# A change to a kernel

A Trainium2 kernel in Tile. Each change is traced through the code before it is run; then its result is given, and at the end why.

## The inputs

From the reference program:

~~~python
D_MODEL = 1024
BATCH = 1
SEQ = 256
DEPTH = 2
GRID_W = 64
CTX_LEN = 256
EPS = 1e-6
MIX_WIDTH = D_MODEL
FOURIER_WIDTH = MIX_WIDTH // 4
N_FOURIER_HEADS = 4
FOURIER_HEAD_DIM = FOURIER_WIDTH // N_FOURIER_HEADS
POOL_WIDTH = MIX_WIDTH // 4
POOL_WINDOWS = (2, 4, 8, 16)
POOL_GROUP_DIM = POOL_WIDTH // len(POOL_WINDOWS)
ATTN_WIDTH = MIX_WIDTH // 2
HEAD_DIM = 128
N_Q_HEADS = ATTN_WIDTH // HEAD_DIM
N_KV_HEADS = 2
Q_PER_KV = N_Q_HEADS // N_KV_HEADS
KV_WIDTH = N_KV_HEADS * HEAD_DIM
ROPE_HALF = HEAD_DIM // 2
ROPE_THETA = 10000.0
Q_BLOCK = 128
F_OFF = 0
P_OFF = F_OFF + FOURIER_WIDTH
Q_OFF = P_OFF + POOL_WIDTH
K_OFF = Q_OFF + ATTN_WIDTH
V_OFF = K_OFF + KV_WIDTH
IN_WIDTH = V_OFF + KV_WIDTH
N_EXPERTS = 16
EC_CAPACITY_FACTOR = 2
EXPERT_FF = D_MODEL
CHUNK = 64
D_RWKV = D_MODEL // 2
RWKV_HEAD = 64
RWKV_HEADS = D_RWKV // RWKV_HEAD
LORA_W = 64
LORA_A = 64
LORA_V = 32
LORA_G = 160
RWKV_GN_EPS = 64e-5
D_MLSTM = D_MODEL // 2
MLSTM_HEADS = 4
CONV_W = 4
def setup_inputs(seed=0):
    out = dict(first_inputs(seed))
    for name, value in second_inputs(seed + 1).items():
        if name != "x":
            out[name + "_2"] = value
    return out
def setup_inputs(seed=0):
    import zlib
    import numpy as np
    out = dict(_drawn_inputs(seed))
    spreads = {}
    factors = {'norm1_g': 6.621,
     'norm2_g': 4.078,
     'q_norm_g': 8.0,
     'k_norm_g': 8.0,
     'rw_w_up_2': 3.898,
     'rw_a0_2': 3.094,
     'rw_k_k_2': 197.382,
     'rw_gn_w_2': 58.832,
     'rw_gn_b_2': 129.879,
     'vres_bias_2': 200.0,
     'ml_conv_b_2': 8.0,
     'ml_i_bias_2': 200.0,
     'ml_norm_w_2': 52.93,
     'ffn1_norm_2': 8.0,
     'rw_k_a_2': 3.926,
     'rw_r_k_2': 4.021,
     'vres_down_2': 8.0,
     'vres_up_2': 8.0,
     'ffn2_norm_2': 8.0}
    for name, (base, spread) in spreads.items():
        noise = np.random.default_rng([zlib.crc32(name.encode()), seed]).standard_normal(out[name].shape)
        drawn = base * np.exp(spread * noise) if base else spread * noise
        out[name] = __import__('jax').numpy.asarray(drawn.astype(out[name].dtype))
    for name, factor in factors.items():
        out[name] = (out[name] * factor).astype(out[name].dtype)
    return out
~~~

## The kernel

This version passes the check below. Parts that the changes do not touch are left out, as marked.

~~~python
from contextlib import ExitStack
import numpy as np
import concourse.bass as bass
import concourse.tile as tile
from concourse import mybir
F32 = mybir.dt.float32
F32R = mybir.dt.float32r
AF = mybir.ActivationFunctionType
ALU = mybir.AluOpType
AX = mybir.AxisListType
# ... lines 11 to 16 stand in the diff
FF = 2816
NFF = FF // 128
EPS = 1e-6
ZR = [12, 13, 14, 4, 5, 6, 7, 0, 1, 2, 3, 8, 9, 10, 11]
def plan():
    seq = []
    def ada(i, secs):
# ... lines 24 to 34 stand in the diff
    def moe(i):
        E = 2 if i == 0 else 4
        for g in range(16 // E):
            for m in ("g", "u", "d"):
# ... lines 39 to 51 stand in the diff
    for l in range(2):
        ffn(seq, l, 1)
        zmix(seq, l)
        ffn(seq, l, 2)
    tiles, cur, w = [], [], 0
    for n, (key, width) in enumerate(seq):
        if w + width > TILE_W or n == n_first:
            tiles.append(cur)
# ... lines 60 to 71 left out
def zmix(seq, l):
# ... lines 73 to 78 left out
    for b in range(8):
        seq.append((("br", l, b), 1024))
    for b in range(8):
        seq.append((("w2", l, b), 1024))
def _kbc(w):
    k, c = w.shape
    return w.reshape(k // 128, 128, c).transpose(1, 0, 2).reshape(128, -1)
def chunk(x, key):
    k = key[0]
# ... lines 88 to 93 stand in the diff
    if k == "fpv":
        _, i, kb = key
        w = x["w_in"][i][kb * 128:kb * 128 + 128]
        return np.concatenate([w[:, :512], w[:, 1280:1536]], axis=1)
    if k == "wo":
        _, i, b = key
# ... lines 100 to 106 stand in the diff
        c = u * FF + j * 128
        return _kbc(x[f"ffn{f}_w_in_2"][l][:, c:c + 128])
    if k == "fo":
        _, l, f, j = key
        return x[f"ffn{f}_w_out_2"][l][j * 128:j * 128 + 128, :]
    if k == "zr":
        _, l, b = key
# ... lines 114 to 123 left out
    if k == "zm":
        _, l, b = key
# ... lines 126 to 130 left out
    if k == "zg":
        _, l, b = key
        c = 1824 + 2056 + (b % 2) * 1024 + (b // 2) * 128
        return _kbc(x["w_in_2"][l][:, c:c + 128])
    if k == "br":
        _, l, b = key
# ... lines 137 to 139 left out
        _, l, b = key
        return _kbc(x["w_out_2"][l][:, b * 128:b * 128 + 128])
    raise KeyError(key)
def consts_first():
# ... lines 144 to 166 left out
    perm = np.zeros((128, 128))
    for d in range(128):
        if d % 64 < 32:
            perm[d + 32, d] = -1.0
        else:
            perm[d - 32, d] = 1.0
    c["perm"] = perm
    c["tri"] = np.concatenate([np.triu(np.ones((128, 128))), np.ones((128, 128)),
# ... lines 175 to 185 stand in the diff
    s0 = np.zeros((128, 8, 128))
    for g in range(8):
# ... lines 188 to 190 left out
    s1 = np.zeros((128, 4, 128))
# ... lines 192 to 196 left out
    bm = np.zeros((128, 512))
    bm[:16, :256] = 1
    bm[16:32, 256:] = 1
    if i == 0:
# ... lines 201 to 207 stand in the diff
        offs[k] = (n, v.shape[1])
        n += v.shape[1]
# ... lines 210 to 249 left out
    sm = np.ones((128, 256))
# ... lines 251 to 261 left out
    for hd in range(4):
# ... lines 263 to 296 left out
    def __init__(self, nc, w, tiles):
        self.nc, self.w, self.tiles = nc, w, tiles
        self.free, self.next, self.off = [], 0, 0
        self.at, self.left, self.buf = {}, {}, {}
        self.limit = len(tiles)
        self.extra = set()
    def add(self, bufs, extra=False):
        for b in bufs:
            self.free.append(b)
            if extra:
                self.extra.add(id(b))
        self.issue()
# ... lines 309 to 325 left out
    def get(self, key):
        return self.at[key]
    def done(self, key):
        n, b = self.buf.pop(key)
        del self.at[key]
        self.left[n] -= 1
        if not self.left[n]:
            self.free.append(b)
            self.issue()
class Bank:
    def __init__(self, bufs):
        self.free = list(bufs)
    def get(self):
        assert self.free, "no buffer left"
        return self.free.pop(0)
    def put(self, *ts):
        for t in ts:
            assert all(t is not f for f in self.free)
            self.free.append(t)
class Dense:
    def __init__(self, nc, st, whl, ahead=2, lag=1):
        self.nc, self.st, self.whl, self.ahead, self.lag = nc, st, whl, ahead, lag
        self.jobs, self.n, self.split_n = [], 0, 0
        self.split, self.evq, self.hooks, self.hold = {}, [], {}, False
    def add(self, jobs):
        self.jobs.extend(jobs)
    def do_split(self, n):
        nc = self.nc
        key = self.jobs[n][0]
# ... lines 355 to 360 left out
        self.split[n] = pair
# ... lines 362 to 364 left out
    def pump(self, k=None):
        stop = len(self.jobs) if k is None else min(len(self.jobs), self.n + k)
        while self.n < stop:
# ... lines 368 to 370 left out
            key, mm, ev = self.jobs[self.n]
# ... lines 372 to 383 left out
    def need(self, n):
        self.pump(max(0, n - self.n))
        self.flush(n)
def build(tc, ins, out, dbg=None, stop=None):
    nc = tc.nc
    V, A, G, PE = nc.vector, nc.scalar, nc.gpsimd, nc.tensor
    es = ExitStack()
    dbg = dbg or (lambda name, ap: None)
    def mm(o, lhsT, rhs, start=True, stop=True):
        PE.matmul(o, lhsT=lhsT, rhs=rhs, start=start, stop=stop, skip_group_check=True)
    def mm3(o, wh, wl, xh, xl, start, stop):
        mm(o, wh, xh, start, False)
        mm(o, wh, xl, False, False)
        mm(o, wl, xh, False, stop)
    def acopy(o, a):
        A.activation(o, a, AF.Copy)
    def tt(e, o, a, b, op):
# ... lines 401 to 410 stand in the diff
    V.memset(onecol, 2.0 ** -15)
# ... lines 412 to 439 stand in the diff
        A.activation(a[:, :n], r, AF.Sqrt)
        V.reciprocal(a[:, :n], a[:, :n])
        tt(V, b[:, :n], a[:, :n], a[:, :n], ALU.mult)
        tt(V, b[:, :n], b[:, :n], r, ALU.mult)
        V.tensor_scalar(b[:, :n], b[:, :n], -0.5, 1.5, op0=ALU.mult, op1=ALU.add)
        tt(V, r, a[:, :n], b[:, :n], ALU.mult)
        rcol.put(a, b)
    sm = Bank([per.tile([128, 512], F32, name=f"sm{i}") for i in range(4)])
    rcol = Bank([per.tile([128, 32], F32, name=f"rc{i}") for i in range(8)])
    fb = ExitStack()
    fbp = fb.enter_context(tc.tile_pool(name="fbp", bufs=1))
    cf_off, cf_n = pack_consts(consts_first())
    cf = fbp.tile([128, cf_n], F32, name="cf")
    C = {k: cf[:, o:o + n] for k, (o, n) in cf_off.items()}
    kf_n = ins["cols1"].shape[1]
    kf = fbp.tile([128, kf_n], F32, name="kf")
    K = {k: kf[:, o:o + n] for k, (o, n) in ins["cols1_off"].items()}
    sw = fbp.tile([128, ins["small1"].shape[1]], F32, name="sw")
# ... lines 458 to 520 stand in the diff
                    for n in range(3)])
        xh = mp.tile([128, 8, 512], F32R, name="xh")
# ... lines 523 to 568 stand in the diff
        vs = S.get()
        vt = [vs[:, n * 256:n * 256 + 256] for n in range(4)]
        pf, pv = [], []
        def fpv_job(kb):
            def run(wh, wl):
                if kb == 0:
                    pf.extend(PS.get() for _ in range(ntb))
                    pv.extend(PS.get() for _ in range(2))
                for tb in range(4):
                    t = slice(tb * 128, tb * 128 + 128)
                    a, b = xh[:, kb, t], xl[:, kb, t]
                    pvv = pv[tb // 2][:, (tb % 2) * 256:(tb % 2) * 256 + 256]
                    first = kb == 0
                    for n, (l, w) in enumerate(((a, wh), (a, wl), (b, wh))):
                        if tb < ntb:
# ... lines 584 to 640 stand in the diff
                p = PS.get()
                for b in range(2):
                    mm(p, fp[2 * s + b][:, cb * 128:cb * 128 + 128], C["dft"][:, b * 512:b * 512 + 512], b == 0, b == 1)
                (V.tensor_copy if cb else acopy)(a[:, cb * 512:cb * 512 + 512], p)
# ... lines 645 to 647 left out
            for cb in range(2):
                o = p[:, cb * 256:cb * 256 + 256]
                mm(o, C["bdc"], a[:, cb * 512:cb * 512 + 256], True, False)
                mm(o, C["bds"], a[:, cb * 512 + 256:cb * 512 + 512], False, True)
# ... lines 652 to 655 left out
            for ob in range(2):
                for cb in range(2):
# ... lines 658 to 666 stand in the diff
                for b in range(2):
                    mm(o, fp[2 * s + b][:, 256 + g * 64:320 + g * 64],
                       C["pool"][:, (b * 4 + g) * 256:(b * 4 + g) * 256 + 256], b == 0, b == 1)
            d = sm.get()
            acopy(d, p)
# ... lines 672 to 675 left out
            sm.put(d)
            d = sm.get()
# ... lines 678 to 725 stand in the diff
                p = box["p"] = PS.get()
                for kb in range(8):
                    c = slice(kb * 128, kb * 128 + 128)
                    mm3(p[:, :nx], wh[:, c], wl[:, c], xh[:, kb, :nx], xl[:, kb, :nx], kb == 0, kb == 7)
            def ev():
                p = box["p"]
                for r in range(nx // 256):
# ... lines 733 to 746 stand in the diff
        R = 32 * NS
        NG = 16 // E
# ... lines 749 to 751 left out
        mp = me.enter_context(tc.tile_pool(name=f"moe{i}", bufs=1))
        S = Bank([mp.tile([128, 1024], F32, name=f"m{n}") for n in range(4 * NBT + 3)])
# ... lines 754 to 758 left out
        aff = mp.tile([128, 2, NS, 16], F32, name="aff")
        cm_off, cm_n = pack_consts(consts_moe(i))
# ... lines 761 to 768 stand in the diff
            ys = [yp[n // 2][:, (n % 2) * 512:(n % 2) * 512 + Tn] for n in range(4)]
# ... lines 770 to 775 stand in the diff
            for tb in range(2 * NS):
                p = PS.get()
                for k4 in range(4):
                    PE.transpose(p[:, k4 * 128:k4 * 128 + 128], ys[k4][:, tb * 128:tb * 128 + 128], ident)
                c = slice(half * 512, half * 512 + 512)
                A.activation(H[tb][0][:, c], p, AF.Copy)
                tt(V, H[tb][1][:, c], p, H[tb][0][:, c].bitcast(F32), ALU.subtract)
# ... lines 783 to 814 left out
        V.tensor_scalar(wT, wT, 0.0, None, op0=ALU.is_lt)
# ... lines 816 to 849 left out
        def gather(bt):
            w = 512 // NS
            xs = [S.get() for _ in range(4)]
            for kb in range(8):
# ... lines 854 to 861 left out
                dst = xs[kb // 2][:, (kb % 2) * 512:(kb % 2) * 512 + 512]
                e = V.tensor_copy if kb % 2 else acopy
# ... lines 864 to 870 stand in the diff
                o = (kb % 2) * 512 + ((g * E + el) % EB) * R
                return xs[kb // 2][:, o:o + R]
            res = []
            for m in ("g", "u"):
                ps = [PS.get(), PS.get()]
                for kb in range(8):
                    for hf in range(2):
                        for el in range(E):
# ... lines 879 to 899 left out
            at = S.get()
            for hf in range(2):
                p = PS.get()
                for k4 in range(4):
                    kb = hf * 4 + k4
                    PE.transpose(p[:, k4 * 128:k4 * 128 + 128], a[:, kb * 128:kb * 128 + 128], ident)
                (V.tensor_copy if hf else acopy)(at[:, hf * 512:hf * 512 + 512], p)
                PS.put(p)
# ... lines 908 to 921 stand in the diff
            S.put(at)
            for kb in range(8):
                p = PS.get()
                mm(p[:, :Tn], y[:, kb * 128:kb * 128 + 128], oht[:, :Tn])
                for r in range(NS):
# ... lines 927 to 946 stand in the diff
    fb.close()
    if stop in ("mix0", "mix1", "moe0", "moe1"):
        es.close()
        return
    second(locals())
    es.close()
# ... lines 953 to 959 stand in the diff
        offs, n = pack_consts(d) if d is not None else (ins[name + "_off"], ins[name].shape[1])
        t = sb.tile([128, n], F32, name=name)
        nc.gpsimd.dma_start(t, ins[name])
        return {k: t[:, o:o + w] for k, (o, w) in offs.items()}
    K = packed("cols2", None)
    C = packed("c2", consts_second())
# ... lines 966 to 969 left out
    S = Bank([sb.tile([128, 1024], F32, name=f"t{n}") for n in range(NSLOT)])
# ... lines 971 to 977 left out
    dn = Dense(nc, st, whl)
    def v4(t):
        return t.rearrange("p (a b) -> p a b", b=256)
    def split(o, src):
        A.activation(o[0], src, AF.Copy)
        tt(V, o[1], src, o[0].bitcast(F32), ALU.subtract)
    rbs = Bank([sb.tile([128, 256], F32, name=f"rb{n}") for n in range(1)])
    class Rms:
        def __init__(self):
            self.p = PS.get()
        def square(self, kb):
            s = self.s = sm.get()
            if kb % 2:
                tt(G, s[:, :256], hx[:, kb], hx[:, kb], ALU.mult)
            else:
                A.activation(s[:, :256], hx[:, kb], AF.Square)
            j = kb % 4
            mm(self.p[32 * j:32 * j + 32, :256], env["mean32"], s[:, :256], kb < 4, kb >= 4)
            sm.put(s)
# ... lines 997 to 1023 left out
        dn.hold = True
# ... lines 1025 to 1030 left out
        dn.hooks[n] = first
        dn.hooks[n + 1] = rms.tokens
        dn.hooks[n + 2] = last
    def block(o, wh, wl, x, start=True):
        for kb in range(8):
# ... lines 1036 to 1048 left out
            def ev():
                p = box["p"]
                a = sm.get()
                tt(V, v4(a), v4(p), rms.rb.rearrange("p (o t) -> p o t", o=1).to_broadcast([128, 2, 256]), ALU.mult)
                PS.put(p)
                b = sm.get()
                A.activation(b[:, 0:256], a[:, 0:256], AF.Silu)
                tt(G, b[:, 0:256], b[:, 0:256], a[:, 256:512], ALU.mult)
                n = 6 + j % 2
                split((P2[0][:, n], P2[1][:, n]), b[:, 0:256])
                sm.put(a, b)
                act[j] = (P2[0][:, n], P2[1][:, n])
            return [(("fi", l, f, j, 0), run_g, None), (("fi", l, f, j, 1), run_u, ev)]
        def out_job(j):
            def run(wh, wl):
                th, tl = act[j]
                for b in range(8):
                    c = slice(b * 128, b * 128 + 128)
                    mm3(po[b // 2][:, (b % 2) * 256:(b % 2) * 256 + 256], wh[:, c], wl[:, c], th, tl,
                        j == 0 and b % 2 == 0, j == NFF - 1)
# ... lines 1069 to 1088 left out
        X = S.get()
        r, k, v = S.get(), S.get(), S.get()
        q2, k2, v2, o2 = {}, {}, {}, {}
# ... lines 1092 to 1095 left out
            def run(wh, wl):
                box["p"] = PS.get()
                block(box["p"][:, 0:256], wh, wl, P2)
# ... lines 1099 to 1165 left out
            def run(wh, wl):
                box["p"] = PS.get()
                block(box["p"][:, 0:256], wh, wl, P2)
            def ev():
                if b % 8 == 0:
                    gate.append((S.get(), S.get()))
                g = gate[b // 8][b % 2]
                o = v4(g)[:, b % 8 // 2]
                tt(V, o, box["p"][:, 0:256], rms.rb, ALU.mult)
                PS.put(box["p"])
                A.activation(o, o, AF.Sigmoid)
            return (("zg", l, b), run, ev)
        n0 = dn.n
        dn.add([zr_job(b) for b in ZR])
        dn.add([zm_job(b) for b in range(16)])
        dn.add([zg_job(b) for b in range(16)])
# ... lines 1182 to 1621 left out
            def run(wh, wl):
                p = box["p"] = PS.get()
                for m in range(2):
                    for kb in range(4):
                        c = slice(m * 512 + kb * 128, m * 512 + kb * 128 + 128)
                        mm3(p[:, m * 256:m * 256 + 256], wh[:, c], wl[:, c], Q2[0][:, 4 * m + kb], Q2[1][:, 4 * m + kb],
                            m == 0 and kb == 0, kb == 3)
# ... lines 1629 to 1643 left out
            def run(wh, wl):
                box["p"] = PS.get()
                block(box["p"][:, 0:256], wh, wl, P2)
            def ev():
                tt(V, hx[:, b], box["p"][:, 0:256], hx[:, b], ALU.add)
                PS.put(box["p"])
                after(b)
            return (("w2", l, b), run, ev)
        n1 = dn.n
        dn.add([br_job(b) for b in range(8)])
        dn.add([w2_job(b) for b in range(8)])
# ... lines 1655 to 1658 left out
    for kb in range(8):
# ... lines 1660 to 1669 left out
    for kb in range(8):
# ... lines 1671 to 1673 left out
    rb = rms.rb
    for tb in range(2):
        o = S.get()
        for half in range(2):
# ... lines 1678 to 1689 left out
def layout(x):
    arr = {}
    tiles = plan()
    arr["xT"] = np.ascontiguousarray(_kbc(x["x"][0].T).reshape(128, 8, 256))
    arr["cT"] = np.ascontiguousarray(_kbc(x["ctx"][0].T).reshape(128, 8, 256))
    offs = {}
    for name, d in (("cf", consts_first()), ("cm0", consts_moe(0)), ("cm1", consts_moe(1)), ("cols1", cols_first(x)),
                    ("c2", consts_second()), ("cols2", cols_second(x)), ("small1", small_first(x))):
        offs[name], _ = pack_consts(d)
# ... lines 1699 to 1705 stand in the diff
    for t in tiles:
        tw = t[-1][1] + t[-1][2]
        v = w[o:o + 128 * tw].reshape(128, tw)
        for key, c, cw in t:
            v[:, c:c + cw] = chunk(x, key)
        o += 128 * tw
    arr["w"] = w
    return arr, offs
_NAMES = ["xT", "cT", "cf", "cm0", "cm1", "cols1", "c2", "cols2", "small1", "lora0", "lora1", "ident", "w"]
def kernel(**inputs):
    import concourse.bacc as bacc
    from concourse.bass_utils import run_bass_kernel_spmd
    arr, offs = layout({k: np.asarray(v) for k, v in inputs.items()})
    nc = bacc.Bacc("TRN2", target_bir_lowering=False, num_devices=1)
    ins, feed = {}, {}
    for n in _NAMES:
        feed[f"in_{n}_dram"] = arr[n]
        ins[n] = nc.dram_tensor(f"in_{n}_dram", arr[n].shape, F32, kind="ExternalInput").ap()
# ... lines 1724 to 1730 left out
~~~

## The check

Each version is built for the chip and then run in the instruction-level simulator with its race detector on. The run must end, and the outputs must be finite and agree with the reference within bounds. A version can fail by a data race, a semaphore race, a deadlock, NaN or inf, wrong values, a read of memory that it has not written, or a refusal by the build. The simulator fills memory that was never written with NaN and refuses most reads of bytes that still belong to an earlier tile. Tile gives a tile its slot at its first write; tiles of one tag take their slots in the order in which the code first writes them, while other ready work may be reordered; a deadlock over slots is found when the kernel is built.

## Change 1, to the kernel above

~~~diff
--- before.py
+++ after.py
@@ -11,6 +11,7 @@
 PSUM = bass.MemoryType.PSUM
 D = 1024
 T = 256
+QKO = [4, 5, 0, 1, 2, 3]
 NSLOT = 18
 START2 = 18
 TILE_W = 3072
@@ -24,11 +25,15 @@
         for s in secs:
             for kb in range(8):
                 seq.append((("ada", i, s, kb), 1024))
+    def ada01(i):
+        for hf in range(2):
+            for kb in range(8):
+                seq.append((("ad0", i, hf, kb), 1024))
     def win(i):
-        for b in range(6):
-            seq.append((("qk", i, b), 1024))
         for kb in range(8):
             seq.append((("fpv", i, kb), 768))
+        for b in QKO:
+            seq.append((("qk", i, b), 1024))
     def wout(i):
         for b in range(8):
             seq.append((("wo", i, b), 1024))
@@ -39,13 +44,14 @@
                 for kb in range(8):
                     for e in range(E):
                         seq.append((("moe", i, m, g * E + e, kb), 1024))
-    ada(0, (0, 1))
+    ada01(0)
     win(0)
     ada(0, (2, 3, 4, 5))
     wout(0)
-    ada(1, range(6))
+    ada01(1)
     moe(0)
     win(1)
+    ada(1, (2, 3, 4, 5))
     wout(1)
     moe(1)
     n_first = len(seq)
@@ -88,6 +94,10 @@
     if k == "ada":
         _, i, s, kb = key
         return x["ada_w"][i, kb * 128:kb * 128 + 128, s * 1024:s * 1024 + 1024]
+    if k == "ad0":
+        _, i, hf, kb = key
+        w = x["ada_w"][i, kb * 128:kb * 128 + 128]
+        return np.concatenate([w[:, hf * 512:hf * 512 + 512], w[:, 1024 + hf * 512:1536 + hf * 512]], 1)
     if k == "qk":
         _, i, b = key
         return _kbc(x["w_in"][i][:, 512 + b * 128:640 + b * 128])
@@ -100,7 +110,11 @@
         return _kbc(x["w_out"][i][:, b * 128:b * 128 + 128])
     if k == "moe":
         _, i, m, e, kb = key
-        w = x[{"g": "w_gate", "u": "w_up", "d": "w_down"}[m]]
+        if m == "d":
+            hf, k2 = divmod(kb, 4)
+            w = x["w_down"][i, e, k2 * 256:k2 * 256 + 256, hf * 512:hf * 512 + 512]
+            return _kbc(w)
+        w = x[{"g": "w_gate", "u": "w_up"}[m]]
         return w[i, e, kb * 128:kb * 128 + 128, :]
     if k == "fi":
         _, l, f, j, u = key
@@ -175,11 +189,6 @@
                                np.zeros((128, 128)), np.triu(np.ones((128, 128)))], 1)
     c["iota"] = np.tile(np.arange(1, 33), (128, 1))
     c["jcol"] = (np.arange(128) % 32 + 1)[:, None]
-    sa = np.zeros((128, 4))
-    for hf in range(2):
-        for r in range(2):
-            sa[32 * hf + r, hf * 2 + r] = sa[64 + 32 * hf + r, hf * 2 + r] = 1
-    c["sela"] = sa
     return {k: np.ascontiguousarray(v, dtype=np.float32) for k, v in c.items()}
 def consts_moe(i):
     c = {}
@@ -201,7 +210,11 @@
         c["blk"] = bm
     return {k: np.ascontiguousarray(v, dtype=np.float32) for k, v in c.items()}
 def consts_common():
-    return {"ident": np.eye(128, dtype=np.float32)}
+    sa = np.zeros((128, 4), np.float32)
+    for hf in range(2):
+        for r in range(2):
+            sa[32 * hf + r, hf * 2 + r] = sa[64 + 32 * hf + r, hf * 2 + r] = 1
+    return np.concatenate([np.eye(128, dtype=np.float32), sa], 1)
 def pack_consts(d):
     offs, n = {}, 0
     for k, v in d.items():
@@ -401,10 +414,10 @@
         e.tensor_tensor(o, a, b, op=op)
     per = es.enter_context(tc.tile_pool(name="per", bufs=1))
     psp = es.enter_context(tc.tile_pool(name="psp", bufs=1, space=PSUM))
-    pass
     PS = Bank([psp.tile([128, 512], F32, name=f"ps{i}") for i in range(8)])
-    ident = per.tile([128, 128], F32, name="ident")
-    nc.sync.dma_start(ident, ins["ident"])
+    common = per.tile([128, 132], F32, name="common")
+    nc.sync.dma_start(common, ins["ident"])
+    ident, sela = common[:, 0:128], common[:, 128:132]
     mean32 = per.tile([128, 32], F32, name="mean32")
     V.memset(mean32, 1.0)
     onecol = per.tile([128, 1], F32, name="onecol")
@@ -412,28 +425,37 @@
     h = per.tile([128, 8, 512], F32, name="h")
     st = Stream(nc, ins["w"], plan())
     ring = [per.tile([128, TILE_W], F32, name=f"ring{i}") for i in range(3)]
-    def rms_bcast(sq, Tn):
-        p = PS.get()
-        for kb in range(8):
-            j = kb % 4
-            mm(p[32 * j:32 * j + 32, :Tn], mean32, sq(kb), kb < 4, kb >= 4)
-        s4 = sm.get()
-        V.tensor_copy(s4[:, :Tn], p[:, :Tn])
-        PS.put(p)
-        nb = Tn // 128
-        p = PS.get()
-        for b in range(nb):
-            mm(p[:, b:b + 1], s4[:, b * 128:b * 128 + 128], onecol)
-        r = rcol.get()
-        V.tensor_scalar(r[:, :nb], p[:, :nb], EPS, None, op0=ALU.add)
-        PS.put(p)
-        sm.put(s4)
-        rsqrt(r[:, :nb])
-        p = PS.get()
-        for b in range(nb):
-            mm(p[:, b * 128:b * 128 + 128], r[:, b:b + 1].to_broadcast([128, 128]), ident)
-        rcol.put(r)
-        return p
+    class Stats:
+        def __init__(self, Tn):
+            self.Tn, self.p = Tn, PS.get()
+        def square(self, kb):
+            Tn, j = self.Tn, kb % 4
+            s = sm.get()
+            if kb % 2:
+                tt(V, s[:, :Tn], h[:, kb, :Tn], h[:, kb, :Tn], ALU.mult)
+            else:
+                A.activation(s[:, :Tn], h[:, kb, :Tn], AF.Square)
+            mm(self.p[32 * j:32 * j + 32, :Tn], mean32, s[:, :Tn], kb < 4, kb >= 4)
+            sm.put(s)
+        def finish(self):
+            Tn = self.Tn
+            s4 = sm.get()
+            V.tensor_copy(s4[:, :Tn], self.p[:, :Tn])
+            PS.put(self.p)
+            nb = Tn // 128
+            p = PS.get()
+            for b in range(nb):
+                mm(p[:, b:b + 1], s4[:, b * 128:b * 128 + 128], onecol)
+            r = rcol.get()
+            V.tensor_scalar(r[:, :nb], p[:, :nb], EPS, None, op0=ALU.add)
+            PS.put(p)
+            sm.put(s4)
+            rsqrt(r[:, :nb])
+            p = PS.get()
+            for b in range(nb):
+                mm(p[:, b * 128:b * 128 + 128], r[:, b:b + 1].to_broadcast([128, 128]), ident)
+            rcol.put(r)
+            return p
     def rsqrt(r):
         n = r.shape[-1]
         a, b = rcol.get(), rcol.get()
@@ -458,63 +480,83 @@
     W = {k: sw[:, o:o + n] for k, (o, n) in ins["small1_off"].items()}
     nc.sync.dma_start(kf, ins["cols1"])
     st.limit = next(n for n, t in enumerate(st.tiles) if t[0][0][0] == "fi")
+    nc.sync.dma_start(h[:, :, 0:256], ins["xT"])
+    nc.sync.dma_start(h[:, :, 256:512], ins["cT"])
     st.add(ring)
-    nc.scalar.dma_start(h[:, :, 0:256], ins["xT"])
-    nc.scalar.dma_start(h[:, :, 256:512], ins["cT"])
-    nc.scalar.dma_start(cf, ins["cf"])
-    nc.scalar.dma_start(sw, ins["small1"])
     xring = [fbp.tile([128, TILE_W], F32, name=f"xring{i}") for i in range(2)]
     st.add(xring, extra=True)
+    nc.gpsimd.dma_start(sw, ins["small1"])
     sil = fbp.tile([128, 8, 32], F32, name="sil")
     V.memset(sil, 0.0)
     A.activation(sil[:, :, 0:2], K["c"].rearrange("p (k r) -> p k r", r=2), AF.Silu)
     mods = [fbp.tile([128, 6, 8, 2], F32, name=f"mods{i}") for i in range(2)]
-    gs = fbp.tile([128, 8, 2], F32, name="gs")
-    def ada_chunk(i, s, kb, p):
-        key = ("ada", i, s, kb)
-        w = st.get(key)
-        for hf in range(2):
-            j = 2 * (kb % 2) + hf
-            mm(p[32 * j:32 * j + 32, :], sil[:, kb, :], w[:, hf * 512:hf * 512 + 512], kb < 2, kb >= 6)
-        st.done(key)
-    def ada_end(i, s, p):
+    gs = [fbp.tile([128, 8, 2], F32, name=f"gs{i}") for i in range(2)]
+    def ada_units(i, secs):
+        box = {}
+        def step(s, kb):
+            def run():
+                if kb == 0:
+                    box["p"] = PS.get()
+                p = box["p"]
+                key = ("ada", i, s, kb)
+                w = st.get(key)
+                for hf in range(2):
+                    j = 2 * (kb % 2) + hf
+                    mm(p[32 * j:32 * j + 32, :], sil[:, kb, :], w[:, hf * 512:hf * 512 + 512], kb < 2, kb >= 6)
+                st.done(key)
+                if kb == 7:
+                    p = ada_turn(p)
+                    tt(V, mods[i][:, s].rearrange("p (h f) r -> p h f r", h=2),
+                       p[:, :16].rearrange("p (f h r) -> p h f r", f=4, h=2),
+                       K["ada_b", i][:, s * 8:s * 8 + 8].rearrange("p (h f o) -> p h f o", h=2, o=1).to_broadcast([128, 2, 4, 2]),
+                       ALU.add)
+                    PS.put(p)
+            return run
+        return [step(s, kb) for s in secs for kb in range(8)]
+    def ada_turn(p):
         a = sm.get()
         V.tensor_copy(a, p)
         PS.put(p)
         p = PS.get()
         for f in range(4):
-            mm(p[:, f * 4:f * 4 + 4], a[:, f * 128:f * 128 + 128], C["sela"])
+            mm(p[:, f * 4:f * 4 + 4], a[:, f * 128:f * 128 + 128], sela)
         sm.put(a)
-        tt(V, mods[i][:, s].rearrange("p (h f) r -> p h f r", h=2),
-           p[:, :16].rearrange("p (f h r) -> p h f r", f=4, h=2),
-           K["ada_b", i][:, s * 8:s * 8 + 8].rearrange("p (h f o) -> p h f o", h=2, o=1).to_broadcast([128, 2, 4, 2]),
-           ALU.add)
-        PS.put(p)
-    def ada_sec(i, s):
-        p = PS.get()
-        for kb in range(8):
-            ada_chunk(i, s, kb, p)
-        ada_end(i, s, p)
-    def gains(i, n, s):
-        V.scalar_tensor_tensor(gs, mods[i][:, s], 1.0, K[n, i].rearrange("p (k o) -> p k o", o=1).to_broadcast([128, 8, 2]),
+        return p
+    def ada_first(i, hf):
+        def step(kb):
+            def run():
+                if kb == 0:
+                    box["p"] = PS.get()
+                p = box["p"]
+                key = ("ad0", i, hf, kb)
+                w = st.get(key)
+                for s in range(2):
+                    j = 2 * (kb % 2) + s
+                    mm(p[32 * j:32 * j + 32, :], sil[:, kb, :], w[:, s * 512:s * 512 + 512], kb < 2, kb >= 6)
+                st.done(key)
+                if kb == 7:
+                    p = ada_turn(p)
+                    b = K["ada_b", i][:, 0:16].rearrange("p (s f o) -> p s f o", s=2, o=1)[:, :, hf * 4:hf * 4 + 4]
+                    for s in range(2):
+                        tt(V, mods[i][:, s, hf * 4:hf * 4 + 4, :],
+                           p[:, :16].rearrange("p (f s r) -> p s f r", f=4, s=2)[:, s],
+                           b[:, s].to_broadcast([128, 4, 2]), ALU.add)
+                    PS.put(p)
+            return run
+        box = {}
+        return [step(kb) for kb in range(8)]
+    def gains(i, n, s, half=None):
+        k = slice(0, 8) if half is None else slice(half * 4, half * 4 + 4)
+        n_ = 8 if half is None else 4
+        V.scalar_tensor_tensor(gs[n == "n2"][:, k], mods[i][:, s, k], 1.0,
+                               K[n, i][:, k].rearrange("p (k o) -> p k o", o=1).to_broadcast([128, n_, 2]),
                                op0=ALU.add, op1=ALU.mult)
-    def squares(Tn):
-        def sq(kb):
-            s = sm.get()
-            if kb % 2:
-                tt(V, s[:, :Tn], h[:, kb, :Tn], h[:, kb, :Tn], ALU.mult)
-            else:
-                A.activation(s[:, :Tn], h[:, kb, :Tn], AF.Square)
-            sm.put(s)
-            return s[:, :Tn]
-        return sq
     def modulated(y, kb, rb, i, sh, Tn):
         for r in range(Tn // 256):
             c = slice(r * 256, r * 256 + 256)
-            V.scalar_tensor_tensor(y[:, c], h[:, kb, c], gs[:, kb, r:r + 1], rb[:, c], op0=ALU.mult, op1=ALU.mult)
+            V.scalar_tensor_tensor(y[:, c], h[:, kb, c], gs[1][:, kb, r:r + 1], rb[:, c], op0=ALU.mult, op1=ALU.mult)
             A.activation(y[:, c], y[:, c], AF.Identity, bias=mods[i][:, sh, kb, r:r + 1])
-    def mixing(i):
-        TB = 4
+    def mixing(i, stats):
         mx = ExitStack()
         mp = mx.enter_context(tc.tile_pool(name=f"mix{i}", bufs=1))
         whl = Bank([(mp.tile([128, 1024], F32R, name=f"wh{n}"), mp.tile([128, 1024], F32R, name=f"wl{n}"))
@@ -523,46 +565,11 @@
         xl = mp.tile([128, 8, 512], F32R, name="xl")
         S = Bank([mp.tile([128, 1024], F32, name=f"s{n}") for n in range(8)])
         dn = Dense(nc, st, whl)
-        def split(e, o, src):
+        nx = 512 if i == 0 else 256
+        ns = nx // 256
+        def split(o, src):
             A.activation(o[0], src, AF.Copy)
             tt(V, o[1], src, o[0].bitcast(F32), ALU.subtract)
-        if i == 0:
-            ada_sec(0, 0)
-            ada_sec(0, 1)
-        gains(i, "n1", 1)
-        rb = rms_bcast(squares(512), 512)
-        for kb in range(8):
-            y = sm.get()
-            modulated(y, kb, rb, i, 0, 512)
-            split(None, (xh[:, kb], xl[:, kb]), y)
-            sm.put(y)
-        PS.put(rb)
-        Q = [S.get(), S.get()]
-        Q = [Q[n // 2][:, (n % 2) * 512:(n % 2) * 512 + 512] for n in range(4)]
-        kk_ = S.get()
-        Kt = [kk_[:, 0:512], kk_[:, 512:1024]]
-        nx = 512 if i == 0 else 256
-        ms = PS.get()
-        def qk_job(b):
-            n = nx if b < 4 else 512
-            box = {}
-            def run(wh, wl):
-                p = box["p"] = PS.get()
-                for kb in range(8):
-                    c = slice(kb * 128, kb * 128 + 128)
-                    mm3(p[:, :n], wh[:, c], wl[:, c], xh[:, kb, :n], xl[:, kb, :n], kb == 0, kb == 7)
-            def ev():
-                p = box["p"]
-                dst = Q[b] if b < 4 else Kt[b - 4]
-                V.tensor_copy(dst[:, :n], p[:, :n])
-                s = sm.get()
-                A.activation(s[:, :n], p[:, :n], AF.Square)
-                PS.put(p)
-                for tb in range(n // 128):
-                    mm(ms[:, b * 4 + tb:b * 4 + tb + 1], s[:, tb * 128:tb * 128 + 128], onecol)
-                sm.put(s)
-            return (("qk", i, b), run, ev)
-        dn.add([qk_job(b) for b in range(6)])
         ntb = 4 if i == 0 else 2
         fps = [S.get() for _ in range(ntb // 2)]
         fp = [fps[n // 2][:, (n % 2) * 512:(n % 2) * 512 + 512] for n in range(ntb)]
@@ -584,57 +591,90 @@
                             mm(pf[tb], l, w[:, 0:512], first and n == 0, kb == 7 and n == 2)
                         mm(pvv, l, w[:, 512:768], first and n == 0 and tb % 2 == 0, kb == 7 and n == 2)
             def ev():
-                if kb < 7:
-                    return
                 for tb in range(ntb):
                     (A.activation(fp[tb], pf[tb], AF.Copy) if tb % 2 else V.tensor_copy(fp[tb], pf[tb]))
                 for tb in range(4):
                     A.activation(vt[tb], pv[tb // 2][:, (tb % 2) * 256:(tb % 2) * 256 + 256], AF.Copy)
                 PS.put(*pf, *pv)
-            return (("fpv", i, kb), run, ev)
+            return (("fpv", i, kb), run, ev if kb == 7 else None)
+        Q = [S.get(), S.get()]
+        Q = [Q[n // 2][:, (n % 2) * 512:(n % 2) * 512 + 512] for n in range(4)]
+        kk_ = S.get()
+        Kt = [kk_[:, 0:512], kk_[:, 512:1024]]
+        rq = {}
+        def qk_job(b):
+            n = nx if b < 4 else 512
+            nb = n // 128
+            box = {}
+            def run(wh, wl):
+                p = box["p"] = PS.get()
+                for kb in range(8):
+                    c = slice(kb * 128, kb * 128 + 128)
+                    mm3(p[:, :n], wh[:, c], wl[:, c], xh[:, kb, :n], xl[:, kb, :n], kb == 0, kb == 7)
+            def ev():
+                p = box["p"]
+                q = (Q[b] if b < 4 else Kt[b - 4])
+                V.tensor_copy(q[:, :n], p[:, :n])
+                s = sm.get()
+                A.activation(s[:, :n], p[:, :n], AF.Square)
+                PS.put(p)
+                p = PS.get()
+                for tb in range(nb):
+                    mm(p[:, tb:tb + 1], s[:, tb * 128:tb * 128 + 128], onecol)
+                r = rq[b] = rcol.get()
+                V.tensor_scalar(r[:, :nb], p[:, :nb], 256.0, EPS, op0=ALU.mult, op1=ALU.add)
+                PS.put(p)
+                rsqrt(r[:, :nb])
+                g = K["qg" if b < 4 else "kg", i]
+                pg = perms[b >= 4]
+                p = PS.get()
+                mm(p[:, :256], pg, q[:, :256])
+                V.scalar_tensor_tensor(s[:, :256], q[:, :256], g, C["cos"], op0=ALU.mult, op1=ALU.mult)
+                tt(V, s[:, 256:512], p[:, :256], C["sin"], ALU.mult)
+                tt(G, q[:, :256], s[:, 0:256], s[:, 256:512], ALU.add)
+                if n == 512:
+                    A.activation(q[:, 256:512], q[:, 256:512], AF.Copy, scale=g)
+                sm.put(s)
+                PS.put(p)
+                if b >= 4:
+                    p = PS.get()
+                    for tb in range(4):
+                        mm(p[:, tb * 128:tb * 128 + 128], r[:, tb:tb + 1].to_broadcast([128, 128]), ident)
+                    tt(V, q, p, q, ALU.mult)
+                    PS.put(p)
+                    rcol.put(r)
+                else:
+                    V.tensor_scalar(r[:, :nb], r[:, :nb], 128.0 ** -0.5, None, op0=ALU.mult)
+            return (("qk", i, b), run, ev)
         dn.add([fpv_job(kb) for kb in range(8)])
-        dn.need(6)
-        rq = rcol.get()
-        nq = 24
-        V.memset(rq, 1.0)
-        if i == 0:
-            V.tensor_scalar(rq[:, :24], ms[:, :24], 256.0, EPS, op0=ALU.mult, op1=ALU.add)
-        else:
-            V.tensor_scalar(rq[:, :16].rearrange("p (a b) -> p a b", b=4)[:, :, 0:2],
-                            ms[:, :16].rearrange("p (a b) -> p a b", b=4)[:, :, 0:2], 256.0, EPS, op0=ALU.mult, op1=ALU.add)
-            V.tensor_scalar(rq[:, 16:24], ms[:, 16:24], 256.0, EPS, op0=ALU.mult, op1=ALU.add)
-        PS.put(ms)
-        rsqrt(rq[:, :nq])
-        dn.pump(2)
-        pg = sm.get()
-        V.tensor_scalar(pg[:, 0:128], C["perm"], K["qg", i], None, op0=ALU.mult)
-        V.tensor_scalar(pg[:, 128:256], C["perm"], K["kg", i], None, op0=ALU.mult)
-        for b in range(6):
-            q = Q[b] if b < 4 else Kt[b - 4]
-            g = K["qg" if b < 4 else "kg", i]
-            p = PS.get()
-            mm(p[:, :256], pg[:, 0:128] if b < 4 else pg[:, 128:256], q[:, :256])
-            t1, t2 = sm.get(), None
-            V.scalar_tensor_tensor(t1[:, :256], q[:, :256], g, C["cos"], op0=ALU.mult, op1=ALU.mult)
-            tt(V, t1[:, 256:512], p[:, :256], C["sin"], ALU.mult)
-            tt(G, q[:, :256], t1[:, 0:256], t1[:, 256:512], ALU.add)
-            if b >= 4 or i == 0:
-                A.activation(q[:, 256:512], q[:, 256:512], AF.Copy, scale=g)
-            sm.put(t1)
-            PS.put(p)
-            if b >= 4:
-                p = PS.get()
-                for tb in range(4):
-                    c = b * 4 + tb
-                    mm(p[:, tb * 128:tb * 128 + 128], rq[:, c:c + 1].to_broadcast([128, 128]), ident)
-                tt(V, q, p, q, ALU.mult)
-                PS.put(p)
+        dn.add([qk_job(b) for b in QKO])
+        rb = stats.finish()
+        for kb in range(8):
+            if kb % 4 == 0:
+                if i == 0:
+                    for u in ada_first(0, kb // 4):
+                        u()
+                gains(i, "n1", 1, kb // 4)
+            y = sm.get()
+            for r in range(2):
+                c = slice(r * 256, r * 256 + 256)
+                sh = mods[i][:, 0, kb, r:r + 1]
+                V.scalar_tensor_tensor(y[:, c], h[:, kb, c], gs[0][:, kb, r:r + 1], rb[:, c], op0=ALU.mult, op1=ALU.mult)
+                A.activation(xh[:, kb, c], y[:, c], AF.Identity, bias=sh)
+                (G if r else V).scalar_tensor_tensor(xl[:, kb, c], y[:, c], sh, xh[:, kb, c].bitcast(F32),
+                                                     op0=ALU.add, op1=ALU.subtract)
+            sm.put(y)
+            if i == 0 and kb == 0:
+                nc.gpsimd.dma_start(cf, ins["cf"])
             dn.pump(1)
-        sm.put(pg)
-        V.tensor_scalar(rq[:, :16], rq[:, :16], 128.0 ** -0.5, None, op0=ALU.mult)
+        PS.put(rb)
+        pgt = sm.get()
+        perms = [pgt[:, 0:128], pgt[:, 128:256]]
+        for n in range(2):
+            V.tensor_scalar(perms[n], C["perm"], K[("qg", "kg")[n], i], None, op0=ALU.mult)
         dn.pump()
-        dbg(f"fp{i}", fp[0])
-        for s in range(2 if i == 0 else 1):
+        sm.put(pgt)
+        def fourier(s):
             c = slice(s * 256, s * 256 + 256)
             a = S.get()
             for cb in range(2):
@@ -658,9 +698,10 @@
                     mm(p[:, ob * 256:ob * 256 + 256], W["wf", i][:, cb * 256 + ob * 128:cb * 256 + ob * 128 + 128],
                        f[:, cb * 256:cb * 256 + 256], cb == 0, cb == 1)
             sm.put(f)
-            p3 = p.rearrange("p (a b) -> p a b", a=2)
-            split(None, (xh[:, 0:2, c], xl[:, 0:2, c]), p3)
+            split((xh[:, 0:2, c], xl[:, 0:2, c]), p.rearrange("p (a b) -> p a b", a=2))
             PS.put(p)
+        def pool(s):
+            c = slice(s * 256, s * 256 + 256)
             p = PS.get()
             for g in range(4):
                 o = p[64 * (g % 2):64 * (g % 2) + 64, g // 2 * 256:g // 2 * 256 + 256]
@@ -678,48 +719,58 @@
             for g in range(2):
                 V.tensor_scalar(d[:, g * 256:g * 256 + 256], p[:, g * 256:g * 256 + 256], K["ps", i][:, g:g + 1], None, op0=ALU.mult)
             PS.put(p)
-            split(None, (xh[:, 2:4, c], xl[:, 2:4, c]), d.rearrange("p (a b) -> p a b", a=2))
+            split((xh[:, 2:4, c], xl[:, 2:4, c]), d.rearrange("p (a b) -> p a b", a=2))
             sm.put(d)
+        def attention(s, hd):
+            nk = 512 if s == 0 else 256
+            nb = nk // 128
+            kv = hd // 2
+            pT = S.get()
+            for tb in range(2):
+                tg = 2 * s + tb
+                p = PS.get()
+                mm(p[:, :nk], Q[hd][:, tg * 128:tg * 128 + 128], Kt[kv][:, 512 - nk:512])
+                sc = rq[hd][:, tg:tg + 1]
+                m = rcol.get()
+                V.reduce_max(m[:, 0:1], p[:, :nk], axis=AX.X)
+                V.tensor_scalar(m[:, 1:2], m[:, 0:1], sc, -1.0, op0=ALU.mult, op1=ALU.mult)
+                e = sm.get()
+                A.activation(e[:, :nk], p[:, :nk], AF.Exp, bias=m[:, 1:2], scale=sc, accum_out=m[:, 2:3])
+                PS.put(p)
+                V.reciprocal(m[:, 3:4], m[:, 2:3])
+                V.tensor_scalar(e[:, :nk], e[:, :nk], m[:, 3:4], None, op0=ALU.mult)
+                rcol.put(m)
+                p = PS.get()
+                for b in range(nb):
+                    PE.transpose(p[:, b * 128:b * 128 + 128], e[:, b * 128:b * 128 + 128], ident)
+                sm.put(e)
+                acopy(pT.rearrange("p (b t) -> p b t", t=256)[:, :nb, tb * 128:tb * 128 + 128],
+                      p[:, :nk].rearrange("p (b t) -> p b t", t=128))
+                PS.put(p)
+            p = PS.get()
+            for b in range(nb):
+                vb = vt[b + 4 - nb]
+                mm(p[:, :256], vb[:, kv * 128:kv * 128 + 128], pT[:, b * 256:b * 256 + 256], b == 0, b == nb - 1)
+            S.put(pT)
+            c = slice(s * 256, s * 256 + 256)
+            split((xh[:, 4 + hd, c], xl[:, 4 + hd, c]), p[:, :256])
+            PS.put(p)
+        units = []
+        for s in range(ns):
+            for hd in range(4):
+                units.append(lambda s=s, hd=hd: attention(s, hd))
+                if hd in (0, 2):
+                    units.append(lambda s=s, f=(fourier, pool)[hd // 2]: f(s))
+        fill = ada_units(i, (2, 3, 4, 5))
+        for n, u in enumerate(units):
+            u()
+            for f in fill[len(fill) * n // len(units):len(fill) * (n + 1) // len(units)]:
+                f()
+        for b in range(4):
+            rcol.put(rq[b])
         S.put(*fps)
-        for s in range(2 if i == 0 else 1):
-            ns = 512 if s == 0 else 256
-            for hd in range(4):
-                kv = hd // 2
-                pT = S.get()
-                for tb in range(2):
-                    tg = 2 * s + tb
-                    p = PS.get()
-                    mm(p[:, :ns], Q[hd][:, tg * 128:tg * 128 + 128], Kt[kv][:, 512 - ns if s else 0:512])
-                    sc = rq[:, hd * 4 + tg:hd * 4 + tg + 1]
-                    m = rcol.get()
-                    V.reduce_max(m[:, 0:1], p[:, :ns], axis=AX.X)
-                    V.tensor_scalar(m[:, 1:2], m[:, 0:1], sc, -1.0, op0=ALU.mult, op1=ALU.mult)
-                    e = sm.get()
-                    A.activation(e[:, :ns], p[:, :ns], AF.Exp, bias=m[:, 1:2], scale=sc, accum_out=m[:, 2:3])
-                    PS.put(p)
-                    V.reciprocal(m[:, 3:4], m[:, 2:3])
-                    V.tensor_scalar(e[:, :ns], e[:, :ns], m[:, 3:4], None, op0=ALU.mult)
-                    rcol.put(m)
-                    p = PS.get()
-                    for b in range(ns // 128):
-                        PE.transpose(p[:, b * 128:b * 128 + 128], e[:, b * 128:b * 128 + 128], ident)
-                    sm.put(e)
-                    acopy(pT.rearrange("p (b t) -> p b t", t=256)[:, :ns // 128, tb * 128:tb * 128 + 128],
-                           p[:, :ns].rearrange("p (b t) -> p b t", t=128))
-                    PS.put(p)
-                p = PS.get()
-                nb = ns // 128
-                for b in range(nb):
-                    vb = vt[b + 4 - nb]
-                    mm(p[:, :256], vb[:, kv * 128:kv * 128 + 128], pT[:, b * 256:b * 256 + 256], b == 0, b == nb - 1)
-                S.put(pT)
-                c = slice(s * 256, s * 256 + 256)
-                split(None, (xh[:, 4 + hd, c], xl[:, 4 + hd, c]), p[:, :256])
-                PS.put(p)
-        rcol.put(rq)
-        if i == 0:
-            for s in range(2, 6):
-                ada_sec(0, s)
+        gains(i, "n2", 4)
+        stats = Stats(nx)
         def wo_job(b):
             box = {}
             def run(wh, wl):
@@ -733,14 +784,13 @@
                     c = slice(r * 256, r * 256 + 256)
                     V.scalar_tensor_tensor(h[:, b, c], p[:, c], mods[i][:, 2, b, r:r + 1], h[:, b, c], op0=ALU.mult, op1=ALU.add)
                 PS.put(p)
+                stats.square(b)
             return (("wo", i, b), run, ev)
         dn.add([wo_job(b) for b in range(8)])
         dn.pump()
-        if i == 0:
-            for s in range(6):
-                ada_sec(1, s)
         mx.close()
-    def moe(i):
+        return stats
+    def moe(i, stats):
         NS = 2 if i == 0 else 1
         Tn = 256 * NS
         E = 2 if NS == 2 else 4
@@ -761,8 +811,8 @@
         cm = mp.tile([128, cm_n], F32, name="cm")
         CM = {k: cm[:, o:o + n] for k, (o, n) in cm_off.items()}
         nc.scalar.dma_start(cm, ins[f"cm{i}"])
-        gains(i, "n2", 4)
-        rb = rms_bcast(squares(Tn), Tn)
+        rb = stats.finish()
+        fill = [u for hf in range(2) for u in ada_first(1, hf)] if i == 0 else []
         lg = PS.get()
         for half in range(2):
             yp = [S.get(), S.get()]
@@ -770,6 +820,9 @@
             for k4 in range(4):
                 kb = half * 4 + k4
                 modulated(ys[k4], kb, rb, i, 3, Tn)
+                for u in fill[:2]:
+                    u()
+                fill = fill[2:]
                 for tb in range(2 * NS):
                     mm(lg[:, tb * 16:tb * 16 + 16], ys[k4][:, tb * 128:tb * 128 + 128],
                        W["wr", i][:, kb * 16:kb * 16 + 16], kb == 0 and tb == 0, kb == 7)
@@ -864,7 +917,7 @@
                 e(dst.rearrange("p (e s j) -> p s e j", s=NS, j=32), p.rearrange("p (s e j) -> p s e j", s=NS, j=32))
                 PS.put(p)
             XS[bt] = xs
-        def group(g):
+        def group(g, nxt=None):
             bt = g * E // EB
             xs = XS[bt]
             def lh(kb, el):
@@ -908,14 +961,16 @@
             S.put(a)
             y = S.get()
             ps = [PS.get(), PS.get()]
-            for kb in range(8):
-                for hf in range(2):
+            for hf in range(2):
+                for k2 in range(4):
+                    for n in range(2):
+                        kb = 2 * k2 + n
+                        for el in range(E):
+                            w = st.get(("moe", i, "d", g * E + el, hf * 4 + k2))
+                            mm(ps[hf][el * R:el * R + R, :], at[:, kb * 128 + el * R:kb * 128 + el * R + R],
+                               w[:, n * 512:n * 512 + 512], kb == 0, kb == 7)
                     for el in range(E):
-                        w = st.get(("moe", i, "d", g * E + el, kb))
-                        mm(ps[hf][el * R:el * R + R, :], at[:, kb * 128 + el * R:kb * 128 + el * R + R],
-                           w[:, hf * 512:hf * 512 + 512], kb == 0, kb == 7)
-                for el in range(E):
-                    st.done(("moe", i, "d", g * E + el, kb))
+                        st.done(("moe", i, "d", g * E + el, hf * 4 + k2))
             for hf in range(2):
                 (V.tensor_copy if hf else acopy)(y[:, hf * 512:hf * 512 + 512], ps[hf])
             PS.put(*ps)
@@ -927,20 +982,29 @@
                     c = slice(r * 256, r * 256 + 256)
                     V.scalar_tensor_tensor(h[:, kb, c], p[:, c], mods[i][:, 5, kb, r:r + 1], h[:, kb, c], op0=ALU.mult, op1=ALU.add)
                 PS.put(p)
+                if nxt is not None:
+                    nxt.square(kb)
             S.put(y)
             sm.put(oht)
         gather(0)
+        nxt = None
         for g in range(NG):
+            if i == 0 and g == NG - 1:
+                nxt = Stats(512)
+            group(g, nxt)
             if NBT == 2 and g == 0:
                 gather(1)
-            group(g)
         me.close()
+        return nxt
+    stats = Stats(512)
+    for kb in range(8):
+        stats.square(kb)
     for i in range(2):
-        mixing(i)
+        stats = mixing(i, stats)
         dbg(f"mix{i}", h)
         if stop == f"mix{i}":
             break
-        moe(i)
+        stats = moe(i, stats)
         dbg(f"moe{i}", h)
         if stop == f"moe{i}":
             break
@@ -953,7 +1017,7 @@
 def second(env):
     tc, nc, ins, out, st, h, PS, sm, rcol, ident, es, dbg, stop = (
         env[k] for k in ("tc", "nc", "ins", "out", "st", "h", "PS", "sm", "rcol", "ident", "es", "dbg", "stop"))
-    mm, mm3, tt, acopy, rms_bcast, rsqrt = (env[k] for k in ("mm", "mm3", "tt", "acopy", "rms_bcast", "rsqrt"))
+    mm, mm3, tt, acopy, rsqrt = (env[k] for k in ("mm", "mm3", "tt", "acopy", "rsqrt"))
     V, A, G, PE = nc.vector, nc.scalar, nc.gpsimd, nc.tensor
     sb = es.enter_context(tc.tile_pool(name="sbp", bufs=1))
     def packed(name, d):
@@ -1699,7 +1763,7 @@
         arr[name] = np.ascontiguousarray(np.concatenate(list(d.values()), 1), dtype=np.float32)
     for l in range(2):
         arr[f"lora{l}"] = lora(x, l)
-    arr["ident"] = np.eye(128, dtype=np.float32)
+    arr["ident"] = consts_common()
     n = sum(128 * (t[-1][1] + t[-1][2]) for t in tiles)
     w = np.empty(n, np.float32)
     o = 0
~~~

### Trace

1. Hunks in the diff's order.
- `QKO` reorders the qk blocks.
- `plan()` gains `ada01`, puts fpv before qk, and moves `ada(1, (2..5))` after `win(1)`.
- `chunk` gains `ad0` and repacks `w_down`.
- `sela` moves from `cf` into `common` [128,132].
- `rms_bcast` becomes the class `Stats`, which holds one PSUM bank.
- The loads of `h`, `sw` and `cf` move queue or place.
- `gs` becomes two tiles, and the ada work is split into closures.
- `mixing` interleaves modulation with the fpv jobs, does the norm per qk job, and runs ada units between attention units.
- `moe` runs `ada_first(1, hf)` inside its modulation loop, walks the down projection hf-first, and squares `h` in the last group of layer 0.
- `gather(1)` moves after `group(0)`, and `second` drops `rms_bcast`.

2. Stream order, with 3 + 2 = 5 buffers of 3072 columns. Can consumption run ahead of the plan in `mixing(0)`? The plan gives 8 `ad0` chunks of hf 0, 8 of hf 1, then fpv. Three 1024 chunks fill a tile, so tiles 0 to 4 hold 15 chunks. Tile 5 holds hf1/kb7, fpv0 and fpv1, 2560 wide. Tile 6 holds fpv2..5, since 4*768 = 3072 and `w + width > TILE_W` is false there. The code consumes hf 0, then fpv0..3, then hf 1. After hf 0, tiles 0 and 1 are finished and tiles 5 and 6 take their buffers; tile 2 still holds hf1/kb0. Job 3 splitting two ahead reaches fpv5, which is in tile 6. The exact split loop is left out, but once fpv2..5 are finished tile 6's buffer goes to tile 7 (fpv6, fpv7, qk4). No key is missing on that count.

3. The rest of the order. `dn.add([qk_job(b) for b in QKO])` matches `for b in QKO`. The 32 ada units follow all qk jobs, as planned, and wo follows them. In `moe(0)` the 16 `ad0` units go two at each of 8 trips, before the experts. Layer 1 consumes fpv, qk, ada and wo in plan order.

4. PSUM banks in `mixing(0)`. `finish` returns one bank, `rb`, after freeing its others. `ada_first(0, 0)` takes one more and frees it. fpv job 0 takes 4 + 2, making 7. At kb 4, `ada_first(0, 1)` takes the eighth. `ada_turn` does `PS.put(p)` before `p = PS.get()`, so the count stays at 8 and the assert holds. After `PS.put(rb)`, qk4 makes 7, and even a second pending job makes 8 before the fpv `ev` returns six. In `ev`, each `PS.put(p)` precedes the next get.

5. Is `perms` read before it exists? The loop pumps one job in each of 8 trips, so it runs exactly the eight fpv jobs; their only `ev` is kb 7's. The qk jobs run in `dn.pump()`, after `perms` is set. A `None` ev is already a legal job form, as in `run_g, None`.

6. Column and scratch banks. `rcol` has 8: four Q statistics stay, the K ones are put back, `rsqrt` takes two, attention one. The peak is 6 or so. `sm` has 4: `pgt` plus `s`, later one or two. `S` holds 2 + 1 + 2 + 1 = 6 of 8, and a unit takes at most one and returns it.

7. Values of `ad0`. `chunk` joins 512 columns of section 0 with 512 of section 1. `j = 2 * (kb % 2) + s` puts section s on quadrants s and 2+s; `sela` maps rows 32*s+r and 64+32*s+r to column s*2+r. The output column f*4+s*2+r agrees with "(f s r)". The bias slice `hf * 4:hf * 4 + 4` agrees with the destination. Start is set at kb 0 and 1, which cover the four quadrants once each; all 128 partitions are written before the copy. Section 1 for `gains(i, "n1", 1, kb // 4)` is therefore ready for its half.

8. The qk norm. `r` has nb columns, 4 for K and 4 or 2 for Q. Attention reads `rq[hd][:, 2*s+tb]`, at most column 3 in layer 0 and 1 in layer 1. Rope and gain act on q before the row scale, as before; the 128^-0.5 factor is kept in the last branch. `s` is overwritten after the matmuls read it, a write-after-read on a tracked tile.

9. The new operand `(G if r else V).scalar_tensor_tensor(xl..., y, sh, xh.bitcast(F32))`. All operands are SBUF, so GpSimd's lack of a PSUM port is not touched. `y` holds the value without shift, and `xh` gets y + sh rounded, so xl = (y + sh) - xh is the old residue. The Trainium skill does not list this instruction by name for GpSimd, which leaves a small build risk. It does say VectorE and GpSimd contend for a shared port, which costs time only.

10. `Stats`. Bank × quadrant clearing comes from `kb < 4`, once per quadrant. The Trainium skill's PSUM page states that `first_mm` clears a bank only on the quadrants written, so quadrants j stay independent; the second visit accumulates. `Stats(nx)` at wo gives 512 then 256, equal to `Tn`. In the last group of `moe(0)`, `nxt.square(kb)` follows the final update of h[:, kb]. `moe(1)` passes None. Both squares read all columns that were updated.

11. Down projection. `_kbc` of rows k2*256..+256 gives two 512-column blocks, so block n is row block 2*k2+n, matching `kb = 2 * k2 + n` on `at`. Key hf*4+k2 advances in plan order. Each element's start falls at kb 0 on its own quadrants of `ps[hf]`.

12. Late loads. `cf` is loaded at kb 0; its first uses (`C["perm"]`, cos, dft) are later in the code. `sela` no longer needs it. `sw` is loaded before `W`. `sil`, `kf` and `h` are written before their readers. `consts_common()` gives [128,132], the shape of `common`; `ident` is columns 0 to 127.

13. `gather(1)` after `group(0)`: `group(0)` reads `XS[0]`, and with two batches of 512 columns group 1 still reads the first. S has 4*2+3 = 11, so both gathers fit beside three. The omitted part of `group` hides its `sm` peak; at the combine loop only `oht` is visibly held, and `square` takes one of four.

14. Space: `gs` adds 64 bytes and `common` 16, with `cf` giving 16 back; the total cannot be formed, and growth is small.

15. Nothing found fails. The riskiest accesses are the out-of-order fpv read against five buffers, closed by tile 6 ending exactly at fpv5, and the eighth bank at kb 4, closed by `PS.put(p)` in `ada_turn`. The residual risk lies in the GpSimd instruction and the unseen split loop. A pass is expected.

Verdict before the run: it passes the check (chance of passing: 83 in 100).

### Result

The version was refused by the build.

~~~text
ValueError: I-197: Engine Pool is invalid for TensorScalarPtr instruction. Must be DVE. A scalar_tensor_tensor runs only on the Vector engine (DVE), and the compiler refuses the program. Use nc.vector.scalar_tensor_tensor
  line 1792, in kernel: build(tc, ins, out)
  line 1003, in build: stats = mixing(i, stats)
  line 664, in mixing: (G if r else V).scalar_tensor_tensor(xl[:, kb, c], y[:, c], sh, xh[:, kb, c].bitcast(F32),
~~~

## Trying a fix

Step 9 named this build risk and let it pass. The builder refuses Engine Pool for I-197, the TensorScalarPtr instruction at line 664, where `G if r else V` selects GpSimd at r = 1. Only DVE accepts `scalar_tensor_tensor`, so both column halves need `V`; operands and arithmetic can stay. No other printed call has this slip.

~~~diff
--- before.py
+++ after.py
@@ -662,6 +662,6 @@
                 V.scalar_tensor_tensor(y[:, c], h[:, kb, c], gs[0][:, kb, r:r + 1], rb[:, c], op0=ALU.mult, op1=ALU.mult)
                 A.activation(xh[:, kb, c], y[:, c], AF.Identity, bias=sh)
-                (G if r else V).scalar_tensor_tensor(xl[:, kb, c], y[:, c], sh, xh[:, kb, c].bitcast(F32),
-                                                     op0=ALU.add, op1=ALU.subtract)
+                V.scalar_tensor_tensor(xl[:, kb, c], y[:, c], sh, xh[:, kb, c].bitcast(F32),
+                                       op0=ALU.add, op1=ALU.subtract)
             sm.put(y)
             if i == 0 and kb == 0:
~~~

Both trips of the `r` loop now build the residue on the engine that the message demands, with the same operands and rounding, and no tile or bank is added. The refusal came early, inside `mixing(0)`, so a later fault may have been hidden: the omitted split loop, the eighth PSUM bank at kb 4, or the SBUF total. The printed counts close on each bank and on the stream order, so a pass is likelier than a second failure. Chance of passing: 83 in 100.

The patched version passed the check.

The patch cures the fault for the check: the run confirms that the build accepts both halves on `V` and that the values agree, though not on a chip, where the patched version was not run. It gives up the part of the change that placed the r = 1 residue on GpSimd, and with it any overlap of that work with the Vector engine. The printed code shows no other call to mend.

## Why change 1 failed

The deciding rule is stated by the builder's message: a `scalar_tensor_tensor` is accepted on the Vector engine alone, wherever its operands lie. Before the change the residue came from `split`, whose `tt(V, o[1], src, o[0].bitcast(F32), ALU.subtract)` is a plain `tensor_tensor`, and each printed `scalar_tensor_tensor` was issued as `V.`, so the rule was never tested.

On a chip. The build refuses this version, so no program exists and nothing reaches a chip.

The trace in hindsight. Step 9 reached the line and let it go. It checked that "All operands are SBUF" and called the rest "a small build risk", so the legality of the operands' memory was taken for legality of the instruction. The printed code gave a warning: GpSimd's arithmetic is `tt(G, ...)` throughout, while each other `scalar_tensor_tensor` is `V.`, so this pairing was new and nothing printed supported it. Step 15 named the instruction as a residual risk but still forecast a pass.

Step 12 has one order wrong: "`sw` is loaded before `W`". The views in `W` are built first, and `nc.gpsimd.dma_start(sw, ins["small1"])` stands later in the code. This is harmless, because `W` only slices `sw` and its printed reads come after the load.

The other residual risk of step 15, the unseen split loop, did not show in the run of the patched version.

To carry over. When a change moves an instruction to another engine, such as `(G if r else V)`, check that this engine accepts that instruction itself, besides its operands' memory. A `scalar_tensor_tensor` belongs to the Vector engine only; on GpSimd the printed arithmetic of the passing code is `tensor_tensor`.
